# A change to a kernel

A Trainium2 kernel in Tile for eight cores. Each change is traced through the code before it is run; then its result is given, and at the end why.

## The inputs

From the reference program:

~~~python
D_MODEL = 1024
BATCH = 1
SEQ = 512
DEPTH = 1
H_A = 8
DQK_A = D_MODEL // 16
DV_A = D_MODEL // 8
QK_A = H_A * DQK_A
V_A = H_A * DV_A
CHUNK = 64
CONV_K = 4
H_B = 8
HD_B = D_MODEL // 8
W_B = H_B * HD_B
QBLK = 128
D_FF = 4 * D_MODEL
EPS = 1e-6
IN_SIZES = (QK_A, QK_A, V_A, V_A, H_A, H_A, W_B, W_B, W_B, D_MODEL, D_MODEL)
IN_COLS = sum(IN_SIZES)
kernel_name = "hybrid_mlstm_stickbreaking_block"
_drawn_inputs = setup_float32
def setup_float32(seed: int = 0) -> dict:
    key = jax.random.key(0)
    ks = jax.random.split(key, 15)
    n = jax.random.normal
    f32 = jnp.float32
    x = n(ks[0], (BATCH, SEQ, D_MODEL), f32)
    norm_mix_g = 1.0 + 0.1 * n(ks[1], (DEPTH, D_MODEL), f32)
    w_in = n(ks[2], (DEPTH, D_MODEL, IN_COLS), f32) * D_MODEL ** -0.5
    b_if = jnp.concatenate([0.5 * n(ks[3], (DEPTH, H_A), f32),
                            3.0 + 0.5 * n(ks[4], (DEPTH, H_A), f32)], axis=-1)
    b_gate = 0.02 * n(ks[5], (DEPTH, 2 * D_MODEL), f32)
    conv_w = n(ks[6], (DEPTH, CONV_K, 2 * QK_A), f32) * CONV_K ** -0.5
    mlstm_norm_g = 1.0 + 0.1 * n(ks[7], (DEPTH, V_A), f32)
    sb_q_norm_g = 1.0 + 0.1 * n(ks[8], (DEPTH, HD_B), f32)
    sb_k_norm_g = 1.0 + 0.1 * n(ks[9], (DEPTH, HD_B), f32)
    w_out = n(ks[10], (DEPTH, D_MODEL, D_MODEL), f32) * D_MODEL ** -0.5
    norm_mlp_g = 1.0 + 0.1 * n(ks[11], (DEPTH, D_MODEL), f32)
    w_up = n(ks[12], (DEPTH, D_MODEL, D_FF), f32) * D_MODEL ** -0.5
    w_down = n(ks[13], (DEPTH, D_FF, D_MODEL), f32) * D_FF ** -0.5
    return {"x": x, "norm_mix_g": norm_mix_g, "w_in": w_in, "b_if": b_if, "b_gate": b_gate,
            "conv_w": conv_w, "mlstm_norm_g": mlstm_norm_g, "sb_q_norm_g": sb_q_norm_g,
            "sb_k_norm_g": sb_k_norm_g, "w_out": w_out, "norm_mlp_g": norm_mlp_g,
            "w_up": w_up, "w_down": w_down}
def setup_float32(seed=0):
    import zlib
    import numpy as np
    out = dict(_drawn_inputs(seed))
    spreads = {}
    factors = {'b_gate': 8.0, 'sb_q_norm_g': 3.372, 'sb_k_norm_g': 3.151}
    for name, (base, spread) in spreads.items():
        noise = np.random.default_rng([zlib.crc32(name.encode()), seed]).standard_normal(out[name].shape)
        drawn = base * np.exp(spread * noise) if base else spread * noise
        out[name] = __import__('jax').numpy.asarray(drawn.astype(out[name].dtype))
    for name, factor in factors.items():
        out[name] = (out[name] * factor).astype(out[name].dtype)
    return out
def setup_inputs():
    return {k: jnp.asarray(v).astype(jnp.bfloat16) for k, v in setup_float32(0).items()}
~~~

## The kernel

This version passes the check below.

~~~python
import math
from contextlib import ExitStack
from concourse import bass, mybir
from concourse.replica_groups import get_hbm_peer
BF = mybir.dt.bfloat16
F32 = mybir.dt.float32
AF = mybir.ActivationFunctionType
OP = mybir.AluOpType
GROUPS = [list(range(8))]
ET = mybir.EngineType
AX = ("core_a", "core_b", "hbm")
EPS = 1e-6
BIG = 1.0e30
def input_shard_spec():
    return {
        "mlstm_norm_g": (None, AX),
        "w_up": (None, None, "hbm"),
    }
def bc(ap, shape):
    return ap.to_broadcast(shape)
def kernel(tc, ins, outs):
    nc = tc.nc
    PE, ACT, DVE, GP, SP = nc.tensor, nc.scalar, nc.vector, nc.gpsimd, nc.sync
    x_d = ins["x"][0]
    w_in = ins["w_in"][0].rearrange("(k p) c -> p k c", p=128)
    out = outs[0][0]
    pid = SP.partition_id()
    gpid = GP.partition_id()
    with (
        tc.sbuf_pool(name="sb", bufs=1) as sb,
        tc.psum_pool(name="ps", bufs=1) as psp,
        ExitStack() as stack,
    ):
        def S(shape, dt, name, tag=None):
            return sb.tile(shape, dt, name=name, tag=tag or name)
        def P(shape, name, b):
            return psp.tile(shape, F32, name=name, tag="b%d" % b, bufs=1)
        x_sb = S([128, 4, 1024], BF, "x_sb")
        wtok = S([128, 8, 514], BF, "wtok")
        def wload(dst, off):
            SP.dma_start(out=dst, in_=w_in[:, :, bass.ds(pid * 128 + off, 128)])
        for i in range(4):
            SP.dma_start(out=x_sb[:, i, :], in_=x_d[i * 128:(i + 1) * 128, :])
        wload(wtok[:, :, 256:384], 3088)
        vrow1 = S([8, 128], BF, "vrow1")
        ACT.dma_start(out=vrow1[:], in_=ins["norm_mix_g"][0].rearrange("(k p) -> k p", p=128))
        vrowA = S([2, 128], BF, "vrowA")
        vrowB = S([1, 128], BF, "vrowB")
        vrowC = S([6, 128], BF, "vrowC")
        bif = S([128, 2], BF, "bif")
        SP.dma_start(out=vrowA[0:1, :], in_=ins["sb_q_norm_g"][:, :])
        SP.dma_start(out=vrowA[1:2, :], in_=ins["sb_k_norm_g"][:, :])
        wfe = S([128, 8, 512], BF, "wfe")
        w16 = S([128, 8, 16], BF, "w16")
        SP.dma_start(out=vrowB[:], in_=ins["mlstm_norm_g"][:, :])
        SP.dma_start(out=w16[:], in_=w_in[:, :, 3072:3088])
        wload(wtok[:, :, 384:512], 4112)
        SP.dma_start(out=wfe[:, :, 0:64], in_=w_in[:, :, bass.ds(pid * 64, 64)])
        SP.dma_start(out=wfe[:, :, 64:128], in_=w_in[:, :, bass.ds(pid * 64 + 512, 64)])
        wload(wtok[:, :, 0:128], 1024)
        wload(wtok[:, :, 128:256], 5136)
        wload(wfe[:, :, 128:256], 2048)
        wload(wfe[:, :, 256:384], 6160)
        wload(wfe[:, :, 384:512], 7184)
        half = nc.s_assert_within(pid & 1, 0, 1)
        other = nc.s_assert_within((pid + 1) & 1, 0, 1)
        vrowD = S([4, 128], BF, "vrowD")
        gm_v = ins["norm_mlp_g"][0].rearrange("(c s k p) -> c s k p", c=2, s=2, p=128)
        for c in range(2):
            SP.dma_start(out=vrowD[2 * c:2 * c + 2, :], in_=gm_v[c, bass.ds(half, 1)].rearrange("s k p -> (s k) p"))
        wout = S([128, 8, 512], BF, "wout")
        wo_v = ins["w_out"][0].rearrange("(k p) c -> p k c", p=128)
        for c in range(2):
            SP.dma_start(out=wout[:, :, c * 256:c * 256 + 256], in_=wo_v[:, :, bass.ds(half * 256 + c * 512, 256)])
        wup = S([128, 8, 2048], BF, "wup")
        wu_v = ins["w_up"][0].rearrange("(c s k p) n -> p c s k n", c=2, s=2, p=128)
        wdn = S([128, 2, 32, 256], BF, "wdn")
        wd_v = ins["w_down"][0].rearrange("(s k p) c -> p s k c", s=2, p=128)
        def load_up(side, k, a, b):
            src = wu_v[:, k // 2, bass.ds((half, other)[side], 1), k % 2, a:b]
            SP.dma_start(out=wup[:, side * 4 + k, a:b], in_=src.rearrange("p s n -> p (s n)"))
        def load_down(c, side, a, n):
            src = wd_v[:, bass.ds((half, other)[side], 1), a:a + n, bass.ds(half * 256 + c * 512, 256)]
            SP.dma_start(out=wdn[:, c, side * 16 + a:side * 16 + a + n], in_=src.rearrange("p s k c -> p (s k) c"))
        for k in range(4):
            load_up(0, k, 0, 2048)
        for k in range(2):
            load_up(1, k, 0, 2048)
        load_up(1, 2, 0, 1024)
        man = tc.manual_schedule(engines={ET.PE, ET.Activation, ET.DVE, ET.Pool, ET.SP})
        stack.enter_context(man)
        ones_b = S([128, 128], BF, "ones_b")
        DVE.memset(ones_b[:], 1.0)
        negh = S([128, 8], F32, "negh")
        DVE.memset(negh[:], -0.5)
        warm = S([128, 512], BF, "warm")
        DVE.memset(warm[:], 0.0)
        zer = S([128, 512], F32, "zer")
        DVE.memset(zer[:], 0.0)
        negones = S([128, 128], BF, "negones")
        DVE.memset(negones[:], -1.0)
        vaug = S([128, 4, 129], BF, "vaug")
        DVE.memset(vaug[:, :, 128:129], 1.0)
        qkp = S([128, 515], BF, "qkp")
        DVE.memset(qkp[:, 0:3], 0.0)
        ident = S([128, 128], BF, "ident")
        GP.affine_select(out=ident[:], in_=ones_b[:], pattern=[[-1, 128]], compare_op=OP.is_equal, fill=0.0, base=0, channel_multiplier=1)
        GP.dma_start(out=bif[:], in_=ins["b_if"][:, :].rearrange("o (t h) -> o t h", t=2)[:, :, bass.ds(gpid, 1)].rearrange("o t h -> o (t h)").to_broadcast([128, 2]))
        GP.dma_start(out=vrowC[2:6, 0:64], in_=ins["conv_w"][0][:, bass.ds(gpid * 64, 64)])
        GP.dma_start(out=vrowC[2:6, 64:128], in_=ins["conv_w"][0][:, bass.ds(gpid * 64 + 512, 64)])
        GP.dma_start(out=vrowC[0:2, :], in_=ins["b_gate"][0].rearrange("(t c) -> t c", t=2)[:, bass.ds(gpid * 128, 128)])
        yrecv = S([128, 2, 8, 64], BF, "yrecv")
        junk = S([128, 1024], BF, "junk")
        junk2 = S([128, 128], BF, "junk2")
        ACT.activation(out=junk2[:, 0:8], in_=negh[:], func=AF.Softplus)
        def warmup(n, b, cols=512):
            wp = P([128, 512], "warm_ps", b)
            for _ in range(n):
                PE.matmul(wp[:, 0:cols], lhsT=warm[:, 0:128], rhs=warm[:, 0:cols], start=True, stop=True)
        warmup(4, 5)
        vp1 = P([128, 8], "vp1", 5)
        PE.matmul(vp1[:], lhsT=vrow1[:], rhs=ident[0:8, 0:8], start=True, stop=True)
        vc1 = S([128, 8], F32, "vc1")
        hT = S([128, 8, 512], BF, "hT")
        ss = S([128, 4], F32, "ss")
        rx = S([128, 4], F32, "rx")
        vb = S([128, 4, 128], BF, "vb")
        qkn = S([128, 4, 2, 128], BF, "qkn")
        gts = S([128, 4, 2], F32, "gts")
        ssq = S([128, 2, 4], F32, "ssq")
        rq = S([128, 2, 4], F32, "rq")
        qkT = S([128, 2, 512], BF, "qkT")
        gqk = S([128, 2], F32, "gqk")
        vc = S([128, 24], F32, "vc")
        tmx = S([128, 4], F32, "tmx")
        epst = S([128, 4], F32, "epst")
        rxb16 = S([128, 4], BF, "rxb16")
        rxb = S([128, 512], BF, "rxb")
        hN = S([128, 8, 512], BF, "hN")
        u_b = S([128, 128], BF, "u_b")
        ident_f = S([128, 128], F32, "ident_f")
        neg_l = S([128, 128], BF, "neg_l")
        mbig = S([128, 128], F32, "mbig")
        x_own = S([128, 512], BF, "x_own")
        pqs = [P([128, 258], "pq", 2 + i) for i in range(4)]
        tps = {}
        def sumsq(i):
            ACT.activation(out=junk[:], in_=x_sb[:, i, :], func=AF.Square, scale=1.0 / 32, accum_out=ss[:, i:i + 1])
            GP.tensor_scalar(tmx[:, i:i + 1], ss[:, i:i + 1], EPS, None, op0=OP.add)
            GP.tensor_tensor(rx[:, i:i + 1], tmx[:, i:i + 1], negh[:, 0:1], op=OP.pow)
        def xtrans(i):
            for hf in range(2):
                tp = P([128, 4, 128], "tp", hf + 6 * (i % 2))
                tps[i, hf] = tp
                for kk in range(4):
                    k = hf * 4 + kk
                    PE.matmul(tp[:, kk, :], lhsT=x_sb[:, i, k * 128:(k + 1) * 128], rhs=ident[:], start=True, stop=True)
        def xevac(i, hf):
            tp = tps[i, hf]
            dst = hT[:, hf * 4:hf * 4 + 4, i * 128:(i + 1) * 128]
            if (i, hf) == (3, 1):
                for kk in range(4):
                    ACT.activation(out=hT[:, 4 + kk, i * 128:(i + 1) * 128], in_=tp[:, kk, :], func=AF.Copy, scale=vc1[:, 4 + kk:5 + kk])
            else:
                DVE.tensor_tensor(dst, tp[:], bc(vc1[:, hf * 4:hf * 4 + 4].unsqueeze(2), [128, 4, 128]), op=OP.mult)
        def proj(i, t):
            ts = slice(i * 128, (i + 1) * 128)
            sl = slice(0, 128) if t == 0 else slice(128, 258)
            for k in range(8):
                PE.matmul(pqs[i][:, sl], lhsT=hT[:, k, ts], rhs=wtok[:, k, 256 + sl.start:256 + sl.stop], start=(k == 0 and t == 0), stop=(k == 7), skip_group_check=True)
            ACT.activation(out=junk2[:], in_=pqs[i][:, t * 128:(t + 1) * 128], func=AF.Square, scale=128.0 ** -0.5, accum_out=ssq[:, t, i:i + 1])
        def qkpow(t, a, b):
            GP.tensor_tensor(rq[:, t, a:b], ssq[:, t, a:b], epst[:, a:b], op=OP.add)
            GP.tensor_tensor(rq[:, t, a:b], rq[:, t, a:b], negh[:, a:b], op=OP.pow)
        def qkscale(i):
            DVE.tensor_tensor(qkn[:, i, :, :], pqs[i][:, 0:256].rearrange("p (a b) -> p a b", a=2), bc(rq[:, :, i:i + 1], [128, 2, 128]), op=OP.mult)
        def qktrans(i2, b):
            q = P([128, 2, 2, 128], "qkT_ps", b)
            for i in range(2):
                for t in range(2):
                    PE.matmul(q[:, t, i, :], lhsT=qkn[:, 2 * i2 + i, t, :], rhs=ident[:], start=True, stop=True)
            DVE.tensor_tensor(qkT[:, :, i2 * 256:(i2 + 1) * 256], q[:].rearrange("p t i b -> p t (i b)"), bc(gqk[:].unsqueeze(2), [128, 2, 256]), op=OP.mult)
        for i in range(4):
            sumsq(i)
        DVE.tensor_copy(vc1[:], vp1[:])
        for i in range(4):
            xtrans(i)
            xevac(i, 0)
            xevac(i, 1)
        proj(0, 0)
        proj(1, 0)
        for t in range(2):
            GP.tensor_copy(wtok[:, :, 512 + t:513 + t], w16[:, :, bass.ds(gpid + 8 * t, 1)])
        GP.affine_select(out=u_b[:], in_=ones_b[:], pattern=[[1, 128]], compare_op=OP.is_ge, fill=0.0, base=0, channel_multiplier=-1)
        proj(2, 0)
        proj(3, 0)
        DVE.tensor_copy(rxb16[:], rx[:])
        DVE.tensor_scalar(epst[:], tmx[:], EPS, None, op0=OP.mult)
        rxp = P([128, 512], "rxp", 1)
        for i in range(4):
            PE.matmul(rxp[:, i * 128:(i + 1) * 128], lhsT=bc(rxb16[:, i:i + 1], [128, 128]), rhs=ident[:], start=True, stop=True)
        ACT.activation(out=rxb[:], in_=rxp[:], func=AF.Copy)
        vps = P([128, 32], "vps", 0)
        PE.matmul(vps[:, 0:2], lhsT=vrowA[:], rhs=ident[0:2, 0:2], start=True, stop=True, skip_group_check=True)
        PE.matmul(vps[:, 2:8], lhsT=vrowC[:], rhs=ident[0:6, 0:6], start=False, stop=True, skip_group_check=True)
        PE.matmul(vps[:, 20:21], lhsT=vrowB[:], rhs=ident[0:1, 0:1], start=False, stop=True, skip_group_check=True)
        DVE.tensor_copy(gqk[:, 0:1], vps[:, 0:1])
        DVE.tensor_scalar(gqk[:, 1:2], vps[:, 1:2], 128.0 ** -0.5, None, op0=OP.mult)
        DVE.tensor_copy(vc[:, 9:15], vps[:, 2:8])
        DVE.tensor_copy(vc[:, 4:5], vps[:, 20:21])
        DVE.tensor_copy(ident_f[:], ident[:])
        def norm_h(a, b):
            for k in range(a, b):
                DVE.tensor_tensor(hN[:, k, :], hT[:, k, :], rxb[:], op=OP.mult)
        norm_h(0, 2)
        GP.affine_select(out=neg_l[:], in_=negones[:], pattern=[[-1, 128]], compare_op=OP.is_ge, fill=0.0, base=0, channel_multiplier=1)
        GP.affine_select(out=mbig[:], in_=zer[:, 0:128], pattern=[[1, 128]], compare_op=OP.is_ge, fill=BIG, base=0, channel_multiplier=-1)
        qkpow(0, 0, 4)
        GP.tensor_tensor(hN[:, 7, :], hT[:, 7, :], rxb[:], op=OP.mult)
        hbias = S([128, 2], F32, "hbias")
        DVE.tensor_scalar(hbias[:], vc[:, 9:11], 0.5, None, op0=OP.mult)
        spf = S([128, 9], F32, "spf")
        sph = S([128, 2, 2, 4], BF, "sph")
        DVE.memset(spf[:, 0:1], 0.0)
        def gate_pre(i):
            DVE.scalar_tensor_tensor(gts[:, i, :], in0=pqs[i][:, 256:258], scalar=rx[:, i:i + 1], in1=bif[:], op0=OP.mult, op1=OP.add)
        for i in range(4):
            proj(i, 1)
            if i % 2 == 1:
                qkpow(1, i - 1, i + 1)
        gate_pre(0)
        norm_h(2, 4)
        gate_pre(1)
        norm_h(4, 6)
        gate_pre(2)
        gate_pre(3)
        ACT.activation(out=spf[:, 1:5], in_=gts[:, :, 1], func=AF.Softplus, scale=-1.0)
        norm_h(6, 7)
        DVE.tensor_tensor_scan(spf[:, 5:9], spf[:, 0:4], zer[:, 0:4], 0.0, op0=OP.add, op1=OP.add)
        spc = spf[:, 1:9].rearrange("p (a b) -> p a b", a=2)
        qkscale(0)
        qkscale(1)
        DVE.tensor_copy(sph[:, :, 0], spc)
        DVE.tensor_tensor(sph[:, :, 1], spc, sph[:, :, 0], op=OP.subtract)
        qkscale(2)
        qkscale(3)
        pqk = P([128, 512], "pqk", 6)
        for k in range(8):
            PE.matmul(pqk[:], lhsT=wfe[:, k, 0:128], rhs=hN[:, k, :], start=(k == 0), stop=(k == 7))
        ACT.activation(out=qkp[:, 3:515], in_=pqk[:], func=AF.Copy)
        cacc = S([128, 512], F32, "cacc")
        cp = [cacc] + [S([128, 512], F32, "cp%d" % j) for j in range(1, 4)]
        for j in range(4):
            ACT.activation(out=cp[j][:], in_=qkp[:, j:j + 512], func=AF.Copy, scale=vc[:, 11 + j:12 + j])
        GP.tensor_tensor(cp[0][:], cp[0][:], cp[1][:], op=OP.add)
        pvs = {}
        def vproj(i, ks=range(8)):
            if i % 2 == 0 and ks[0] == 0:
                pvs[i // 2] = P([128, 2, 256], "pv", 7 - i // 2)
            pv = pvs[i // 2]
            for k in ks:
                PE.matmul(pv[:, i % 2, :], lhsT=hN[:, k, i * 128:(i + 1) * 128], rhs=wtok[:, k, 0:256], start=(k == 0), stop=(k == 7))
        def vevac(i2):
            pv = pvs[i2]
            DVE.tensor_copy(vaug[:, 2 * i2:2 * i2 + 2, 0:128], pv[:, :, 0:128])
            if i2 == 0:
                vbevac(0)
        def vbevac(i2):
            DVE.tensor_scalar(vb[:, 2 * i2:2 * i2 + 2, :], pvs[i2][:, :, 128:256], 0.5, None, op0=OP.mult)
        vproj(0, range(4))
        qktrans(0, 0)
        vproj(0, range(4, 8))
        qktrans(1, 4)
        pBt = P([128, 512], "pBt", 6)
        pB = pBt[:, 0:8]
        for h in range(2):
            PE.matmul(pB, lhsT=(u_b, ones_b)[h][:], rhs=sph[:, h].rearrange("p a b -> p (a b)"), start=(h == 0), stop=(h == 1), skip_group_check=True)
        pb = S([128, 4], F32, "pb")
        cc_ = S([128, 4], F32, "c_s")
        c16 = S([128, 4], BF, "c16")
        c32 = S([128, 4], F32, "c32")
        DVE.tensor_reduce(out=pb[:], in_=pB.rearrange("p (a b) -> p b a", a=2), op=OP.add, axis=mybir.AxisListType.X)
        DVE.tensor_tensor(cc_[:], gts[:, :, 0], pb[:], op=OP.add)
        DVE.tensor_copy(c16[:], cc_[:])
        DVE.tensor_scalar(c32[:], cc_[:], -math.log(32.0), None, op0=OP.add)
        vproj(1)
        OFF = [0, 512, 1024, 896]
        Z = [P([128, 512], "z0", 1), P([128, 512], "z1", 2), P([128, 512], "z2", 3)]
        zv = [Z[0][:, 0:512], Z[1][:, 0:384], Z[2][:, 0:256], Z[1][:, 384:512]]
        sp = S([128, 1280], BF, "sp")
        at = S([128, 1280], BF, "at")
        wt = S([128, 1280], BF, "wt")
        pt = S([128, 1280], BF, "pt")
        def blk(t, j, a=0, n=None):
            return t[:, OFF[j] + a:OFF[j] + (512 - 128 * j if n is None else a + n)]
        for j in (0, 1, 3, 2):
            PE.matmul(zv[j], lhsT=qkT[:, 1, j * 128:(j + 1) * 128], rhs=qkT[:, 0, j * 128:512], start=(j != 3), stop=False, skip_group_check=True)
        pcb = P([128, 512], "pcb", 5)
        for j in range(4):
            PE.matmul(pcb[:, j * 128:(j + 1) * 128], lhsT=bc(c16[:, j:j + 1], [128, 128]), rhs=ident[:], start=True, stop=True)
        vevac(0)
        DVE.tensor_tensor(cp[2][:], cp[2][:], cp[3][:], op=OP.add)
        DVE.tensor_tensor(cp[0][:], cp[0][:], cp[2][:], op=OP.add)
        mb = S([128, 512], F32, "mb")
        DVE.tensor_tensor_scan(mb[:], pcb[:], zer[:], 0.0, op0=OP.max, op1=OP.max)
        mdg = S([128, 4, 128], F32, "mdg")
        for a, b, z in ((0, 512, Z[0][:]), (512, 1024, Z[1][:]), (1024, 1280, Z[2][:, 0:256])):
            ACT.activation(out=sp[:, a:b], in_=z, func=AF.Softplus)
        h2r = S([128, 4, 128], BF, "h2r")
        uR = S([128, 2050], BF, "uR")
        NP = 2
        CW = 512 // NP
        grecv = [S([128, 8, CW], BF, "gr%d" % c) for c in range(NP)]
        cc = stack.enter_context(tc.collective(replica_groups=GROUPS, shared_outs=[yrecv[:], h2r[:], uR[:]] + [g[:] for g in grecv], sems=10))
        def causal(t):
            for j in (0, 1, 3, 2):
                GP.affine_select(out=blk(t, j, 0, 128), in_=blk(t, j, 0, 128), pattern=[[1, 128]], compare_op=OP.is_gt, fill=0.0, base=0, channel_multiplier=-1)
        causal(sp)
        GP.tensor_tensor(mdg[:], mb[:].rearrange("p (a b) -> p a b", a=4), bc(mbig[:].unsqueeze(1), [128, 4, 128]), op=OP.add)
        th2 = S([128, 512], BF, "th2")
        ACT.activation(out=th2[:], in_=cacc[:], func=AF.Tanh, scale=0.5)
        vproj(2)
        for j in range(4):
            n = 512 - 128 * j
            PE.matmul(zv[j], lhsT=neg_l[:], rhs=blk(sp, j), start=False, stop=(j == 3), skip_group_check=True)
            for j2 in range(j + 1, 4):
                PE.matmul(zv[j][:, (j2 - j) * 128:n], lhsT=negones[:], rhs=blk(sp, j2), start=False, stop=(j2 == 3), skip_group_check=True)
        qk2 = S([64, 2, 512], BF, "qk2")
        for t, a, b in ((0, 0, 512), (1, 0, 128), (1, 128, 512)):
            DVE.scalar_tensor_tensor(qk2[:, t, a:b], in0=th2[64 * t:64 * t + 64, a:b], scalar=1.0, in1=cacc[64 * t:64 * t + 64, a:b], op0=OP.add, op1=OP.mult)
        em = S([128, 4], F32, "em")
        mdx = S([128, 4, 128], F32, "mdx")
        GP.tensor_tensor(mdx[:], mb[:].rearrange("p (a b) -> p a b", a=4), bc(ident_f[:].unsqueeze(1), [128, 4, 128]), op=OP.mult)
        xu = nc.s_assert_within(gpid * 2 - (gpid & 1), 0, 13)
        for c in range(2):
            GP.tensor_copy(x_own[:, c * 256:c * 256 + 256], x_sb[:].rearrange("p i (u f) -> p (i u) f", f=256)[:, bass.ds(xu + 2 * c, 1), :].rearrange("p a b -> p (a b)"))
        for j in range(3):
            ACT.activation(out=blk(wt, j, 128, 384 - 128 * j), in_=mb[:, (j + 1) * 128:512], func=AF.Exp, scale=-1.0, bias=c32[:, j:j + 1])
        for j in (0, 1, 3, 2):
            ACT.activation(out=blk(wt, j, 0, 128), in_=mdg[:, j, :], func=AF.Exp, scale=-1.0, bias=c32[:, j:j + 1])
        for a, b, z in ((0, 512, Z[0][:]), (512, 1024, Z[1][:]), (1024, 1280, Z[2][:, 0:256])):
            ACT.activation(out=at[:, a:b], in_=z, func=AF.Exp)
        causal(at)
        vproj(3)
        vevac(1)
        def gate(t, b, lo=0, hi=512):
            pt_ = P([128, hi - lo], "pgate", b)
            qs = slice(lo, hi)
            for k in range(8):
                PE.matmul(pt_[:], lhsT=wfe[:, k, 128 * (t + 1):128 * (t + 2)], rhs=hN[:, k, qs], start=(k == 0), stop=(k == 7))
            ACT.activation(out=tg[:, t, qs], in_=pt_[:], func=AF.Tanh, scale=0.5, bias=hbias[:, t - 1:t])
        g0 = P([128, 512], "g0", 7)
        def gate0(ks):
            for k in ks:
                PE.matmul(g0[:], lhsT=wfe[:, k, 128:256], rhs=hN[:, k, :], start=(k == 0), stop=(k == 7))
        gate0(range(1))
        tg = S([128, 3, 512], BF, "tg")
        s_ps = [P([128, 512], "s0", 0), P([128, 512], "s1", 4), P([128, 512], "s2", 5)]
        sv = [s_ps[0][:, 0:512], s_ps[1][:, 0:384], s_ps[2][:, 0:256], s_ps[1][:, 384:512]]
        for j in (0, 1, 3, 2):
            PE.matmul(sv[j], lhsT=qk2[:, 1, j * 128:(j + 1) * 128], rhs=qk2[:, 0, j * 128:512], start=True, stop=True, skip_group_check=True)
        for a, b, z in ((0, 512, s_ps[0][:]), (512, 1024, s_ps[1][:]), (1024, 1280, s_ps[2][:, 0:256])):
            DVE.tensor_tensor(pt[:, a:b], z, wt[:, a:b], op=OP.mult)
        vbevac(1)
        g4 = S([128, 1], F32, "g4")
        DVE.tensor_scalar(g4[:], vc[:, 4:5], 0.25, None, op0=OP.mult)
        DVE.tensor_reduce(out=em[:], in_=mdx[:], op=OP.add, axis=mybir.AxisListType.X)
        GP.tensor_tensor(em[:], pb[:], em[:], op=OP.subtract)
        gate0(range(1, 8))
        ACT.activation(out=tg[:, 0, :], in_=g0[:], func=AF.Tanh, scale=0.5)
        ACT.activation(out=em[:], in_=em[:], func=AF.Exp)
        numb = S([128, 4, 128], BF, "numb")
        ssn = S([128, 4], F32, "ssn")
        dd = S([128, 4], F32, "dd")
        d2 = S([128, 4], F32, "d2")
        rn = S([128, 4], F32, "rn")
        dgn = S([128, 4, 128], BF, "dgn")
        npss = []
        for i2 in range(2):
            nps = P([128, 2, 256], "nps", (6, 0)[i2])
            npss.append(nps)
            for ii in range(2):
                i = i2 * 2 + ii
                for j in range(i + 1):
                    PE.matmul(nps[:, ii, 0:129], lhsT=blk(pt, j, (i - j) * 128, 128), rhs=vaug[:, j, :], start=(j == 0), stop=(j == i))
            DVE.tensor_copy(numb[:, 2 * i2:2 * i2 + 2, :], nps[:, :, 0:128])
            for ii in range(2):
                i = i2 * 2 + ii
                ACT.activation(out=junk2[:], in_=numb[:, i, :], func=AF.Square, scale=128.0 ** -0.5, accum_out=ssn[:, i:i + 1])
            den = nps[:, :, 128:129].rearrange("p a b -> p (a b)")
            sl = slice(2 * i2, 2 * i2 + 2)
            DVE.tensor_tensor(dd[:, sl], den, em[:, sl], op=OP.max)
            DVE.scalar_tensor_tensor(dd[:, sl], in0=den, scalar=-1.0, in1=dd[:, sl], op0=OP.mult, op1=OP.max)
            DVE.scalar_tensor_tensor(d2[:, sl], in0=dd[:, sl], scalar=EPS, in1=dd[:, sl], op0=OP.mult, op1=OP.mult)
            GP.tensor_tensor(rn[:, sl], ssn[:, sl], d2[:, sl], op=OP.add)
            GP.tensor_tensor(rn[:, sl], rn[:, sl], negh[:, 0:2], op=OP.pow)
        gate(1, 4)
        gto = S([128, 512], BF, "gto")
        DVE.tensor_scalar(gto[:], tg[:, 0, :], 1.0, g4[:], op0=OP.add, op1=OP.mult)
        for i in range(4):
            DVE.tensor_scalar(dgn[:, i, :], ident[:], rn[:, i:i + 1], None, op0=OP.mult)
        ga = S([128, 512], BF, "ga")
        DVE.scalar_tensor_tensor(ga[:], in0=tg[:, 1, :], scalar=1.0, in1=gto[:], op0=OP.add, op1=OP.mult)
        yb_ps = P([128, 512], "yb_ps", 1)
        for j in range(4):
            PE.matmul(yb_ps[:, j * 128:512], lhsT=vb[:, j, :], rhs=blk(at, j), start=(j == 0), stop=(j == 3), skip_group_check=True)
        def halves(ap):
            return ap.rearrange("p (g q t) -> p q g t", g=4, q=2)
        def gate2(q, b):
            pt_ = P([128, 4, 64], "pgate", b)
            for k in range(8):
                PE.matmul(pt_[:], lhsT=wfe[:, k, 384:512], rhs=halves(hN[:, k, :])[:, q], start=(k == 0), stop=(k == 7))
            ACT.activation(out=tg2[:, q], in_=pt_[:], func=AF.Tanh, scale=0.5, bias=hbias[:, 1:2])
        tg2 = S([128, 2, 4, 64], BF, "tg2")
        gate2(0, 5)
        ya_ps = P([128, 512], "ya_ps", 2)
        for i in range(4):
            PE.matmul(ya_ps[:, i * 128:(i + 1) * 128], lhsT=numb[:, i, :], rhs=dgn[:, i, :], start=True, stop=True)
        t1 = S([128, 2, 4, 64], BF, "t1")
        t2 = S([128, 2, 4, 64], BF, "t2")
        yah = S([128, 4, 64], BF, "yah")
        ysend = S([128, 2, 8, 64], BF, "ysend")
        for q in range(2):
            if q == 0:
                DVE.tensor_tensor(t1[:, 0], halves(ya_ps[:])[:, 0], halves(ga[:])[:, 0], op=OP.mult)
                ACT.activation(out=yah[:], in_=halves(ya_ps[:])[:, 1], func=AF.Copy)
                GP.tensor_tensor(t1[:, 1], yah[:], halves(ga[:])[:, 1], op=OP.mult)
                gate2(1, 3)
            DVE.scalar_tensor_tensor(t2[:, q], in0=tg2[:, q], scalar=1.0, in1=halves(yb_ps[:])[:, q], op0=OP.add, op1=OP.mult)
            k, a = ((6, 1024), (7, 0))[q]
            DVE.tensor_copy(wup[0:1, k, a:a + 1], t1[0:1, q, 0, 0:1])
            load_up(1, k - 4, a, 2048)
            DVE.tensor_tensor(ysend[:, q].rearrange("p (g h) t -> p g h t", h=2), bc(t1[:, q].unsqueeze(2), [128, 4, 2, 64]), bc(t2[:, q].unsqueeze(2), [128, 4, 2, 64]), op=OP.add)
            inc = cc.remote_dma_broadcast_einops(yrecv[:, q], ysend[:, q], remote_sem=cc.sems[q], rearrange="R p S f -> S p R f")
            cc.wait_inc(cc.sems[q], inc, acquire=[yrecv[:, q]])
        load_down(0, 0, 0, 8)
        load_down(0, 0, 8, 8)
        h2 = S([128, 4, 128], BF, "h2")
        x2b = S([128, 4, 128], BF, "x2b")
        x2s = S([128, 4, 128], BF, "x2s")
        uS = S([128, 2050], BF, "uS")
        sqf = S([128, 4], F32, "sqf")
        r2 = S([128, 1], F32, "r2")
        x2h = S([128, 512], F32, "x2h")
        gsend = [S([128, CW], BF, "gs%d" % c) for c in range(NP)]
        outv = out.rearrange("(g p) (c n) -> p g c n", p=128, c=2)
        xps = [P([128, 2, 128], "x2ps", 6), P([128, 2, 128], "x2ps", 7)]
        for m in range(4):
            PE.matmul(xps[m // 2][:, m % 2, :], lhsT=x_own[:, m * 128:(m + 1) * 128], rhs=ident[:], start=(m % 2 == 0), stop=False, skip_group_check=True)
        gps = P([128, 4], "gps", 0)
        PE.matmul(gps[:], lhsT=vrowD[:], rhs=ident[0:4, 0:4], start=True, stop=True)
        ACT.activation(out=vc[:, 0:4], in_=gps[:], func=AF.Copy)
        warmup(4, 4)
        def pair(dst, src, sem):
            for arm in tc.SwitchCoreId([ET.Pool], n=128):
                p = get_hbm_peer(arm.pa)
                cc.remote_dma(dst, src, remote_sem=sem, pid=p.peer_pid, routing_id=p.peer_routing_id, dma_engine_mask=p.peer_dma_mask)
            cc.wait_inc(sem, 16, acquire=[dst])
        for q in range(2):
            for m in range(4):
                for rr in range(8):
                    PE.matmul(xps[m // 2][:, m % 2, q * 64:(q + 1) * 64], lhsT=wout[:, rr, m * 128:(m + 1) * 128], rhs=yrecv[:, q, rr, :], start=False, stop=(rr == 7 and q == 1), skip_group_check=True)
        for m2 in range(2):
            xp = xps[m2]
            ms = slice(2 * m2, 2 * m2 + 2)
            for m in (2 * m2, 2 * m2 + 1):
                DVE.tensor_scalar(h2[:, m, :], xp[:, m - 2 * m2, :], vc[:, m:m + 1], None, op0=OP.mult)
            ACT.activation(out=x2s[:, ms, :], in_=xp[:], func=AF.Square)
            ACT.activation(out=x2b[:, ms, :], in_=xp[:], func=AF.Copy)
        pair(h2r[:], h2[:], cc.sems[2])
        DVE.tensor_copy(wdn[0:1, 0, 16, 0:1], h2[0:1, 0, 0:1])
        load_down(0, 1, 0, 8)
        load_down(0, 1, 8, 8)
        load_down(1, 0, 0, 8)
        load_down(1, 0, 8, 8)
        ups = [P([128, 4, 128], "up", b) for b in (4, 0, 1, 2)]
        def up_part(f4, ks, src, k0):
            for ff in range(4):
                f = f4 * 4 + ff
                for k in ks:
                    PE.matmul(ups[f4][:, ff, :], lhsT=wup[:, k, f * 128:(f + 1) * 128], rhs=src[:, k - k0, :], start=(k == 0 and ff == 0), stop=(k == 7), skip_group_check=True)
        for k in range(4):
            up_part(0, (k,), h2, 0)
        for f4 in range(1, 4):
            up_part(f4, (0, 1, 2, 3), h2, 0)
        sq = P([128, 1], "sq", 5)
        for k in range(4):
            PE.matmul(sq[:], lhsT=x2s[:, k, :], rhs=ones_b[:, 0:1], start=(k == 0), stop=(k == 3))
        DVE.tensor_copy(sqf[:, 0:1], sq[:])
        DVE.tensor_copy(uS[:, 2048:2049], sqf[:, 0:1])
        DVE.tensor_tensor(uS[:, 2049:2050], sqf[:, 0:1], uS[:, 2048:2049], op=OP.subtract)
        xt = P([128, 4, 128], "xt", 3)
        for mm in range(4):
            PE.matmul(xt[:, mm, :], lhsT=x2b[:, mm, :], rhs=ident[:], start=True, stop=True)
        ACT.activation(out=x2h[:], in_=xt[:].rearrange("p a b -> p (a b)"), func=AF.Copy)
        for f4 in range(4):
            up_part(f4, (4, 5, 6, 7), h2r, 4)
            rl = sb.tile([128, 512], F32, name="rl", tag="rl", bufs=2)
            ACT.activation(out=rl[:], in_=ups[f4][:].rearrange("p a b -> p (a b)"), func=AF.Relu)
            DVE.tensor_tensor(uS[:, f4 * 512:(f4 + 1) * 512], rl[:], rl[:], op=OP.mult)
            if f4 % 2 == 1:
                us = slice(f4 * 512 - 512, 2050 if f4 == 3 else 1024)
                pair(uR[:, us], uS[:, us], cc.sems[3 + f4 // 2])
                if f4 == 1:
                    DVE.tensor_copy(wdn[0:1, 1, 16, 0:1], uS[0:1, 1023:1024])
                    load_down(1, 1, 0, 4)
                else:
                    DVE.tensor_copy(wdn[0:1, 1, 20, 0:1], uS[0:1, 2047:2048])
                    load_down(1, 1, 4, 4)
                    load_down(1, 1, 8, 8)
        cols = ((0, 0, 256), (1, 0, 128), (1, 128, 256))
        dns = [P([128, b - a], "dn", bank) for (c, a, b), bank in zip(cols, (6, 7, 3))]
        def down(n, side):
            src = (uS, uR)[side]
            c, a, b = cols[n]
            for f in range(16):
                PE.matmul(dns[n][:], lhsT=src[:, f * 128:(f + 1) * 128], rhs=wdn[:, c, side * 16 + f, a:b], start=(f == 0 and side == 0), stop=(f == 15 and side == 1))
        down(0, 0)
        DVE.tensor_tensor(sqf[:, 1:2], uR[:, 2048:2049], uR[:, 2049:2050], op=OP.add)
        DVE.tensor_tensor(sqf[:, 2:3], sqf[:, 0:1], sqf[:, 1:2], op=OP.add)
        DVE.tensor_scalar(r2[:], sqf[:, 2:3], 1.0 / 1024, EPS, op0=OP.mult, op1=OP.add)
        DVE.reciprocal(r2[:], r2[:])
        def scale(n):
            c, a, b = cols[n]
            DVE.scalar_tensor_tensor(gsend[c][:, a:b], in0=dns[n][:], scalar=r2[:], in1=x2h[:, c * CW + a:c * CW + b], op0=OP.mult, op1=OP.add)
        def finish(c, parts, sem0):
            for n, (a, b) in enumerate(parts):
                inc = cc.remote_dma_broadcast_einops(grecv[c][a:b], gsend[c][a:b], remote_sem=cc.sems[sem0 + n], repeat="R p f -> S p R f")
                cc.wait_inc(cc.sems[sem0 + n], inc, acquire=[grecv[c][a:b]])
            for (a, b), eng in zip(parts, (SP, ACT, SP)):
                eng.dma_start(out=outv[a:b, :, c, :], in_=grecv[c][a:b].rearrange("p (g h) f -> p g (h f)", h=2))
        down(0, 1)
        scale(0)
        finish(0, ((0, 64), (64, 128)), 5)
        down(1, 0)
        down(2, 0)
        for n in (1, 2):
            down(n, 1)
            scale(n)
        finish(1, ((0, 64), (64, 96), (96, 128)), 7)
~~~

## The check

Each version is built for the chip and then run in the instruction-level simulator with its race detector on. The run must end, and the outputs must be finite and agree with the reference within bounds. A version can fail by a data race, a semaphore race, a deadlock, NaN or inf, wrong values, a read of memory that it has not written, or a refusal by the build. The simulator fills memory that was never written with NaN and refuses most reads of bytes that still belong to an earlier tile. Tile gives a tile its slot at its first write; tiles of one tag take their slots in the order in which the code first writes them, while other ready work may be reordered; a deadlock over slots is found when the kernel is built.

## Change 1, to the kernel above

~~~diff
--- before.py
+++ after.py
@@ -86,7 +86,6 @@
             load_up(0, k, 0, 2048)
         for k in range(2):
             load_up(1, k, 0, 2048)
-        load_up(1, 2, 0, 1024)
         man = tc.manual_schedule(engines={ET.PE, ET.Activation, ET.DVE, ET.Pool, ET.SP})
         stack.enter_context(man)
         ones_b = S([128, 128], BF, "ones_b")
@@ -109,7 +108,8 @@
         GP.dma_start(out=vrowC[2:6, 0:64], in_=ins["conv_w"][0][:, bass.ds(gpid * 64, 64)])
         GP.dma_start(out=vrowC[2:6, 64:128], in_=ins["conv_w"][0][:, bass.ds(gpid * 64 + 512, 64)])
         GP.dma_start(out=vrowC[0:2, :], in_=ins["b_gate"][0].rearrange("(t c) -> t c", t=2)[:, bass.ds(gpid * 128, 128)])
-        yrecv = S([128, 2, 8, 64], BF, "yrecv")
+        TQ = ((0, 48), (48, 96), (96, 128))
+        yrecv = [S([128, 8, b - a], BF, "yr%d" % q) for q, (a, b) in enumerate(TQ)]
         junk = S([128, 1024], BF, "junk")
         junk2 = S([128, 128], BF, "junk2")
         ACT.activation(out=junk2[:, 0:8], in_=negh[:], func=AF.Softplus)
@@ -311,7 +311,7 @@
         NP = 2
         CW = 512 // NP
         grecv = [S([128, 8, CW], BF, "gr%d" % c) for c in range(NP)]
-        cc = stack.enter_context(tc.collective(replica_groups=GROUPS, shared_outs=[yrecv[:], h2r[:], uR[:]] + [g[:] for g in grecv], sems=10))
+        cc = stack.enter_context(tc.collective(replica_groups=GROUPS, shared_outs=[h2r[:], uR[:]] + [y[:] for y in yrecv] + [g[:] for g in grecv], sems=11))
         def causal(t):
             for j in (0, 1, 3, 2):
                 GP.affine_select(out=blk(t, j, 0, 128), in_=blk(t, j, 0, 128), pattern=[[1, 128]], compare_op=OP.is_gt, fill=0.0, base=0, channel_multiplier=-1)
@@ -343,31 +343,21 @@
         causal(at)
         vproj(3)
         vevac(1)
-        def gate(t, b, lo=0, hi=512):
-            pt_ = P([128, hi - lo], "pgate", b)
-            qs = slice(lo, hi)
-            for k in range(8):
-                PE.matmul(pt_[:], lhsT=wfe[:, k, 128 * (t + 1):128 * (t + 2)], rhs=hN[:, k, qs], start=(k == 0), stop=(k == 7))
-            ACT.activation(out=tg[:, t, qs], in_=pt_[:], func=AF.Tanh, scale=0.5, bias=hbias[:, t - 1:t])
         g0 = P([128, 512], "g0", 7)
         def gate0(ks):
             for k in ks:
                 PE.matmul(g0[:], lhsT=wfe[:, k, 128:256], rhs=hN[:, k, :], start=(k == 0), stop=(k == 7))
         gate0(range(1))
-        tg = S([128, 3, 512], BF, "tg")
+        tg = S([128, 512], BF, "tg")
         s_ps = [P([128, 512], "s0", 0), P([128, 512], "s1", 4), P([128, 512], "s2", 5)]
         sv = [s_ps[0][:, 0:512], s_ps[1][:, 0:384], s_ps[2][:, 0:256], s_ps[1][:, 384:512]]
         for j in (0, 1, 3, 2):
             PE.matmul(sv[j], lhsT=qk2[:, 1, j * 128:(j + 1) * 128], rhs=qk2[:, 0, j * 128:512], start=True, stop=True, skip_group_check=True)
         for a, b, z in ((0, 512, s_ps[0][:]), (512, 1024, s_ps[1][:]), (1024, 1280, s_ps[2][:, 0:256])):
             DVE.tensor_tensor(pt[:, a:b], z, wt[:, a:b], op=OP.mult)
-        vbevac(1)
-        g4 = S([128, 1], F32, "g4")
-        DVE.tensor_scalar(g4[:], vc[:, 4:5], 0.25, None, op0=OP.mult)
         DVE.tensor_reduce(out=em[:], in_=mdx[:], op=OP.add, axis=mybir.AxisListType.X)
         GP.tensor_tensor(em[:], pb[:], em[:], op=OP.subtract)
-        gate0(range(1, 8))
-        ACT.activation(out=tg[:, 0, :], in_=g0[:], func=AF.Tanh, scale=0.5)
+        gate0(range(1, 6))
         ACT.activation(out=em[:], in_=em[:], func=AF.Exp)
         numb = S([128, 4, 128], BF, "numb")
         ssn = S([128, 4], F32, "ssn")
@@ -384,6 +374,9 @@
                 for j in range(i + 1):
                     PE.matmul(nps[:, ii, 0:129], lhsT=blk(pt, j, (i - j) * 128, 128), rhs=vaug[:, j, :], start=(j == 0), stop=(j == i))
             DVE.tensor_copy(numb[:, 2 * i2:2 * i2 + 2, :], nps[:, :, 0:128])
+        gate0(range(6, 8))
+        for i2 in range(2):
+            nps = npss[i2]
             for ii in range(2):
                 i = i2 * 2 + ii
                 ACT.activation(out=junk2[:], in_=numb[:, i, :], func=AF.Square, scale=128.0 ** -0.5, accum_out=ssn[:, i:i + 1])
@@ -394,45 +387,74 @@
             DVE.scalar_tensor_tensor(d2[:, sl], in0=dd[:, sl], scalar=EPS, in1=dd[:, sl], op0=OP.mult, op1=OP.mult)
             GP.tensor_tensor(rn[:, sl], ssn[:, sl], d2[:, sl], op=OP.add)
             GP.tensor_tensor(rn[:, sl], rn[:, sl], negh[:, 0:2], op=OP.pow)
-        gate(1, 4)
+        vbevac(1)
+        g4 = S([128, 1], F32, "g4")
+        DVE.tensor_scalar(g4[:], vc[:, 4:5], 0.25, None, op0=OP.mult)
+        ACT.activation(out=tg[:], in_=g0[:], func=AF.Tanh, scale=0.5)
         gto = S([128, 512], BF, "gto")
-        DVE.tensor_scalar(gto[:], tg[:, 0, :], 1.0, g4[:], op0=OP.add, op1=OP.mult)
-        for i in range(4):
-            DVE.tensor_scalar(dgn[:, i, :], ident[:], rn[:, i:i + 1], None, op0=OP.mult)
         ga = S([128, 512], BF, "ga")
-        DVE.scalar_tensor_tensor(ga[:], in0=tg[:, 1, :], scalar=1.0, in1=gto[:], op0=OP.add, op1=OP.mult)
+        def tv(ap, q, g=4):
+            return ap.rearrange("p (g t) -> p g t", g=g)[:, :, TQ[q][0]:TQ[q][1]]
+        def fl(ap, q, lo=0):
+            a, b = TQ[q]
+            return ap[:, 4 * a + lo * (b - a):4 * b]
+        def pv3(ap, q):
+            return fl(ap, q).rearrange("p (g t) -> p g t", g=4)
+        tgs = [S([128, 512], BF, "tgs%d" % t) for t in range(2)]
+        gps2 = [P([128, 512], "pg1", 4), P([128, 512], "pg2", 5)]
         yb_ps = P([128, 512], "yb_ps", 1)
-        for j in range(4):
-            PE.matmul(yb_ps[:, j * 128:512], lhsT=vb[:, j, :], rhs=blk(at, j), start=(j == 0), stop=(j == 3), skip_group_check=True)
-        def halves(ap):
-            return ap.rearrange("p (g q t) -> p q g t", g=4, q=2)
-        def gate2(q, b):
-            pt_ = P([128, 4, 64], "pgate", b)
+        ya_ps = P([128, 512], "ya_ps", 2)
+        t1 = S([128, 512], BF, "t1")
+        t2 = S([128, 512], BF, "t2")
+        ysend = [S([128, 8, b - a], BF, "ys%d" % q) for q, (a, b) in enumerate(TQ)]
+        def gate(t, q):
             for k in range(8):
-                PE.matmul(pt_[:], lhsT=wfe[:, k, 384:512], rhs=halves(hN[:, k, :])[:, q], start=(k == 0), stop=(k == 7))
-            ACT.activation(out=tg2[:, q], in_=pt_[:], func=AF.Tanh, scale=0.5, bias=hbias[:, 1:2])
-        tg2 = S([128, 2, 4, 64], BF, "tg2")
-        gate2(0, 5)
-        ya_ps = P([128, 512], "ya_ps", 2)
+                PE.matmul(fl(gps2[t], q), lhsT=wfe[:, k, 128 * (t + 2):128 * (t + 3)], rhs=tv(hN[:, k, :], q), start=(k == 0), stop=(k == 7), skip_group_check=True)
+            ACT.activation(out=fl(tgs[t], q), in_=fl(gps2[t], q), func=AF.Tanh, scale=0.5, bias=hbias[:, t:t + 1])
+        def yb(q):
+            for j in range(4):
+                PE.matmul(fl(yb_ps, q, j), lhsT=vb[:, j, :], rhs=tv(blk(at, j), q, 4 - j), start=(j == 0), stop=(j == 3), skip_group_check=True)
+        def dgns(i2):
+            for i in (2 * i2, 2 * i2 + 1):
+                DVE.tensor_scalar(dgn[:, i, :], ident[:], rn[:, i:i + 1], None, op0=OP.mult)
+        def gas(q):
+            DVE.scalar_tensor_tensor(pv3(ga, q), in0=pv3(tgs[0], q), scalar=1.0, in1=tv(gto[:], q), op0=OP.add, op1=OP.mult)
+        def t1s(q):
+            DVE.tensor_tensor(pv3(t1, q), tv(ya_ps[:], q), pv3(ga, q), op=OP.mult)
+        def t2s(q):
+            DVE.scalar_tensor_tensor(fl(t2, q), in0=fl(tgs[1], q), scalar=1.0, in1=fl(yb_ps, q), op0=OP.add, op1=OP.mult)
+        ups_gated = (((2, 0, 1024),), ((2, 1024, 1536),), ((2, 1536, 2048), (3, 0, 2048)))
+        def send(q):
+            n = TQ[q][1] - TQ[q][0]
+            for k, a, b in ups_gated[q]:
+                DVE.tensor_copy(wup[0:1, 4 + k, a:a + 1], fl(t1, q)[0:1, 0:1])
+                load_up(1, k, a, b)
+            DVE.tensor_tensor(ysend[q][:].rearrange("p (g h) t -> p g h t", h=2), bc(pv3(t1, q).unsqueeze(2), [128, 4, 2, n]), bc(pv3(t2, q).unsqueeze(2), [128, 4, 2, n]), op=OP.add)
+            inc = cc.remote_dma_broadcast_einops(yrecv[q][:], ysend[q][:], remote_sem=cc.sems[(0, 1, 10)[q]], rearrange="R p S f -> S p R f")
+            cc.wait_inc(cc.sems[(0, 1, 10)[q]], inc, acquire=[yrecv[q][:]])
+        gate(0, 0)
+        yb(0)
+        gate(1, 0)
+        gate(0, 1)
+        yb(1)
+        dgns(0)
+        DVE.tensor_scalar(gto[:], tg[:], 1.0, g4[:], op0=OP.add, op1=OP.mult)
+        gas(0)
+        dgns(1)
+        t2s(0)
         for i in range(4):
             PE.matmul(ya_ps[:, i * 128:(i + 1) * 128], lhsT=numb[:, i, :], rhs=dgn[:, i, :], start=True, stop=True)
-        t1 = S([128, 2, 4, 64], BF, "t1")
-        t2 = S([128, 2, 4, 64], BF, "t2")
-        yah = S([128, 4, 64], BF, "yah")
-        ysend = S([128, 2, 8, 64], BF, "ysend")
-        for q in range(2):
-            if q == 0:
-                DVE.tensor_tensor(t1[:, 0], halves(ya_ps[:])[:, 0], halves(ga[:])[:, 0], op=OP.mult)
-                ACT.activation(out=yah[:], in_=halves(ya_ps[:])[:, 1], func=AF.Copy)
-                GP.tensor_tensor(t1[:, 1], yah[:], halves(ga[:])[:, 1], op=OP.mult)
-                gate2(1, 3)
-            DVE.scalar_tensor_tensor(t2[:, q], in0=tg2[:, q], scalar=1.0, in1=halves(yb_ps[:])[:, q], op0=OP.add, op1=OP.mult)
-            k, a = ((6, 1024), (7, 0))[q]
-            DVE.tensor_copy(wup[0:1, k, a:a + 1], t1[0:1, q, 0, 0:1])
-            load_up(1, k - 4, a, 2048)
-            DVE.tensor_tensor(ysend[:, q].rearrange("p (g h) t -> p g h t", h=2), bc(t1[:, q].unsqueeze(2), [128, 4, 2, 64]), bc(t2[:, q].unsqueeze(2), [128, 4, 2, 64]), op=OP.add)
-            inc = cc.remote_dma_broadcast_einops(yrecv[:, q], ysend[:, q], remote_sem=cc.sems[q], rearrange="R p S f -> S p R f")
-            cc.wait_inc(cc.sems[q], inc, acquire=[yrecv[:, q]])
+        gate(1, 1)
+        gate(0, 2)
+        yb(2)
+        gate(1, 2)
+        t1s(0)
+        send(0)
+        for q in (1, 2):
+            gas(q)
+            t1s(q)
+            t2s(q)
+            send(q)
         load_down(0, 0, 0, 8)
         load_down(0, 0, 8, 8)
         h2 = S([128, 4, 128], BF, "h2")
@@ -450,16 +472,15 @@
         gps = P([128, 4], "gps", 0)
         PE.matmul(gps[:], lhsT=vrowD[:], rhs=ident[0:4, 0:4], start=True, stop=True)
         ACT.activation(out=vc[:, 0:4], in_=gps[:], func=AF.Copy)
-        warmup(4, 4)
         def pair(dst, src, sem):
             for arm in tc.SwitchCoreId([ET.Pool], n=128):
                 p = get_hbm_peer(arm.pa)
                 cc.remote_dma(dst, src, remote_sem=sem, pid=p.peer_pid, routing_id=p.peer_routing_id, dma_engine_mask=p.peer_dma_mask)
             cc.wait_inc(sem, 16, acquire=[dst])
-        for q in range(2):
+        for q, (a, b) in enumerate(TQ):
             for m in range(4):
                 for rr in range(8):
-                    PE.matmul(xps[m // 2][:, m % 2, q * 64:(q + 1) * 64], lhsT=wout[:, rr, m * 128:(m + 1) * 128], rhs=yrecv[:, q, rr, :], start=False, stop=(rr == 7 and q == 1), skip_group_check=True)
+                    PE.matmul(xps[m // 2][:, m % 2, a:b], lhsT=wout[:, rr, m * 128:(m + 1) * 128], rhs=yrecv[q][:, rr, :], start=False, stop=(rr == 7 and q == 2), skip_group_check=True)
         for m2 in range(2):
             xp = xps[m2]
             ms = slice(2 * m2, 2 * m2 + 2)
~~~

### Trace

1. The diff in order.
   - The ungated `load_up(1, 2, 0, 1024)` goes.
   - `yrecv` becomes three tiles of widths 48, 48, 32 from `TQ`.
   - `shared_outs` lists them; `sems` goes from 10 to 11.
   - The old `gate` goes; `tg` shrinks to `[128, 512]`.
   - `vbevac(1)` and `g4` leave the place before the `em` reduction; `gate0(range(1, 8))` is split into `range(1, 6)` and `range(6, 8)`.
   - The `nps` loop splits: matmuls and `numb` copies first, statistics in a second loop.
   - `vbevac(1)`, `g4` and the `tg` activation now follow both loops.
   - New helpers tile the gates (banks 4, 5), `yb_ps` (bank 1), `ya_ps` (bank 2), `t1`, `t2`, `ysend` by thirds.
   - Sends use semaphores 0, 1, 10; the remaining `wup` loads are gated per third.
   - `warmup(4, 4)` goes; the `wout` loop runs over `TQ`.

2. Does `wup` stay fully loaded? Side 1 is rows 4 to 7. Rows 4 and 5 come from `for k in range(2)`. `ups_gated` gives row 6 columns 0–1024 at q=0, 1024–1536 at q=1, 1536–2048 at q=2, and row 7 columns 0–2048 at q=2. Every column is covered before `up_part(f4, (4, 5, 6, 7), h2r, 4)`. Each one-element `tensor_copy` into `wup` is overwritten by the load that follows, a write-after-write that Tile tracks. Closed.

3. Semaphores. The sends take `(0, 1, 10)[q]`; `pair` uses 2, 3, 4; `finish` uses 5, 6 and then 7, 8, 9. Eleven semaphores give indices 0 to 10, each used for one transfer. No sharing arises.

4. Shapes at q=0, q=1, q=2. `fl` gives columns 0–192, 192–384, 384–512, that is four groups of 48, 48 and 32 tokens. `tv(hN[:, k, :], q)` is `[128, 4, n]`, the same 4n elements. For `yb(1)` with j=3, `fl(yb_ps, 1, 3)` is columns 192+144=336 to 384, 48 wide; `tv(blk(at, 3), 1, 1)` is `[128, 1, 48]`. For q=2, j=1: 384+32=416 to 512 is 96, and `tv(blk(at, 1), 2, 3)` is 3 × 32 = 96. `ysend` is `[128, 8, n]`, viewed as `[128, 4, 2, n]`, and both broadcast inputs match it. Consistent.

5. Does a `start=True` for a later third destroy an earlier one in the same bank? The Trainium skill's PSUM page says that `first_mm` clears bits over the bank and leaves data. In `gate(t, q)` the eight matmuls of third q finish their accumulation before third q+1 starts in that bank, since PE issue order is program order and matmuls complete in order. `yb(q)` runs j=0 to 3 before `yb(q+1)`, and j=0 covers the whole third. Sums stand. While PE writes third 1 of `gps2[0]`, the ACT read of third 0 lies in the same bank; it is one tile, and Tile serialises two engines on one bank within a tensor.

6. The split of `gate0`: `g0` sits alone in bank 7, k=0, then 1–5, then 6–7, with start at 0 and stop at 7; the `nps` matmuls between them go to banks 6 and 0. The accumulation bits of bank 7 are untouched. The `tg` activation now comes after `gate0(range(6, 8))`. Data-wise it is sound.

7. The moved `vbevac(1)`. It is
   `DVE.tensor_scalar(vb[:, 2 * i2:2 * i2 + 2, :], pvs[i2][:, :, 128:256], 0.5, None, op0=OP.mult)`
   with i2=1, so it reads `pvs[1]`. That tile is made by `pvs[i // 2] = P([128, 2, 256], "pv", 7 - i // 2)` at i=2: bank 7 − 1 = 6, tag `b6`, `bufs=1`. `vproj(2)` and `vproj(3)` write it; `vevac(1)` reads columns 0–128 and, because `if i2 == 0` guards the call, does not run `vbevac(1)`. So the last reader of `pvs[1]` is the moved call.

8. Who writes tag `b6` next? `nps = P([128, 2, 256], "nps", (6, 0)[i2])` with i2=0 is bank 6, tag `b6`. Its first write is the PE matmul `nps[:, 0, 0:129]` with i=0, j=0. With one buffer, that write gets its slot only after `pvs[1]` is released, and a release depends on all accessors of the tile. Can anything else supply the slot? `bufs=1` in `P` says no.

9. The order of DVE after the change:
   - `pt` multiplies, three of them;
   - `tensor_reduce` into `em`;
   - `DVE.tensor_copy(numb[:, 0:2, :], nps[:, :, 0:128])`, for bank 6;
   - the copy for i2=1, bank 0;
   - `dd` and `d2` operations for both halves;
   - `vbevac(1)`.
   
   The `numb` copy for i2=0 needs the bank-6 matmuls. These need `pvs[1]` released. That release needs `vbevac(1)`, which stands behind the `numb` copy on DVE. This is a cycle: PE waits for DVE's later instruction, and DVE waits for PE.

10. Could DVE run `vbevac(1)` early? Its data is ready once `vproj(3)` ends. But the section is under `tc.manual_schedule(engines={ET.PE, ET.Activation, ET.DVE, ET.Pool, ET.SP})`, which lists DVE, so the written order is the queue order on that engine as the code has it; and the Trainium skill says that VectorE is strict FIFO. Before the change `vbevac(1)` stood ahead of the `nps` loop, so the slot was freed first. Only if the schedule still moved ready DVE work would the cycle open. The printed lines show none.

11. The other slots, for comparison. Bank 7: `g0` follows `pvs[0]`, whose last read is `vbevac(0)` inside `vevac(0)`, earlier on DVE; open. Bank 0: the second `nps` follows `s0`, read by the first `pt` multiply; open. Bank 4 and bank 5: `gps2` follows `s1` and `s2`, read by the `pt` multiplies. Bank 1 follows `Z[0]`, last read by the `at` exponential. Bank 2 follows `Z[1]`, likewise. Bank 7 again: `xps[1]` follows `g0`, read by the `tg` activation, which sits ahead. Bank 4 again: `ups[0]` follows `pg1`. None of these has a reader behind its successor's consumer.

12. The rest of the changed arithmetic. `t1s` reads one PSUM tensor, `ya_ps`, with `ga` in SBUF; `t2s` reads `yb_ps` with `tgs[1]` in SBUF. Each takes one PSUM input on VectorE, which is legal. GpSimd touches no PSUM; the old `yah` path is gone with its names. In the output projection, `xps` columns a to b accumulate onto the residual written with `start` at m even, and `stop` now comes at `rr == 7 and q == 2`. No second fault appears.

13. Weighing. The one finding is the bank-6 slot cycle of steps 7 to 10: `pvs[1]` is held by `vbevac(1)`, written behind a copy that needs the next tile of the same tag. It does not depend on timing, and slot deadlocks are found when the kernel is built. A deadlock is the forecast; the remaining doubt is only whether ready DVE work is allowed ahead of written order.

Verdict before the run: it deadlocks (chance of passing: 5 in 100).

### Result

The version deadlocked.

~~~text
concourse.bass_interp.DeadlockException: Deadlock detected!
Tile nps_593 (needed by I-594, InstMatmult from kernel.py::375) is waiting for a slot of tag 'b6' of pool 'ps' (bufs=1); all of that tag's slots are held by pv_496.
If the tiles on a line above must be live at the same time, raise bufs= for their tag or give some of them another tag.
Core 0, ins I-595, InstMatmult from kernel.py::375 deadlocked waiting for instruction I-594, InstMatmult from kernel.py::375 to start in instruction I-595
Core 0, ins I-596, InstMatmult from kernel.py::375 deadlocked waiting for instruction I-594, InstMatmult from kernel.py::375 to start in instruction I-596
Core 0, ins I-597, InstTensorCopy from kernel.py::376 deadlocked waiting for instruction I-594, InstMatmult from kernel.py::375 to complete in instruction I-597
Core 0, ins I-597, InstTensorCopy from kernel.py::376 deadlocked waiting for instruction I-596, InstMatmult from kernel.py::375 to complete in instruction I-597
Core 0, ins I-603, InstMatmult from kernel.py::375 deadlocked waiting for instruction I-602, InstMatmult from concourse/kernel
~~~

## Trying a fix

Steps 8 and 9 found it: `nps_593`, needed by I-594, waits for tag `b6` held by `pv_496`, while I-597, the `numb` copy, waits for I-594 ahead of `vbevac(1)`. That read must return before the `nps` loop; its former place suffices. The message is cut after I-603.

~~~diff
--- before.py
+++ after.py
@@ -356,4 +356,5 @@
         for a, b, z in ((0, 512, s_ps[0][:]), (512, 1024, s_ps[1][:]), (1024, 1280, s_ps[2][:, 0:256])):
             DVE.tensor_tensor(pt[:, a:b], z, wt[:, a:b], op=OP.mult)
+        vbevac(1)
         DVE.tensor_reduce(out=em[:], in_=mdx[:], op=OP.add, axis=mybir.AxisListType.X)
         GP.tensor_tensor(em[:], pb[:], em[:], op=OP.subtract)
@@ -388,5 +389,4 @@
             GP.tensor_tensor(rn[:, sl], ssn[:, sl], d2[:, sl], op=OP.add)
             GP.tensor_tensor(rn[:, sl], rn[:, sl], negh[:, 0:2], op=OP.pow)
-        vbevac(1)
         g4 = S([128, 1], F32, "g4")
         DVE.tensor_scalar(g4[:], vc[:, 4:5], 0.25, None, op0=OP.mult)
~~~

`vbevac(1)` then needs only `vproj(3)`, which PE issues before the `nps` matmuls, so `pvs[1]` leaves bank 6 before DVE reaches the first `numb` copy. The move adds no tile and no SBUF or PSUM space. The remaining risk is a fault hidden behind the deadlock, in the thirds of `yb_ps` and the gates or in the three sends; their column counts and the other bank successions come out consistent, so a pass is likely. Chance of passing: 88 in 100.

The patched version passed the check.

The run confirms that the restored order frees the slot and that the simulator finds no second fault; the patched version was not run on a chip. The patch cures the fault for the check and gives up the later place of `vbevac(1)`. "That read must return before the `nps` loop" is too strong: by the code, and with the first `nps` left on tag `b6`, it need only precede the first `numb` copy on DVE, which is untested. "Needs only `vproj(3)`" omits `vproj(2)`.

## Why change 1 failed

The deciding rule is that the first write of a tile whose tag is full waits for the release of the holder, and the release waits for the holder's last reader. The message shows the wait for the slot; the reader and its place on DVE come from the code.

Before the change, `vbevac(1)` stood on DVE ahead of the `nps` loop, so its read depended on nothing that bank 6's next tile had to supply.

On a chip. The build stops while the instructions are being ordered, so no program exists and nothing reaches a chip.

The trace in hindsight. The forecast was right. Steps 7 to 9 decided it and hold. The message confirms the shared slot and the copy's wait on the matmuls; its printed part does not name `vbevac(1)`, whose place comes from the code. Step 10 rested on an inference, that `manual_schedule` keeps the written DVE order; the deadlock, and the pass once that one call was moved, bear it out. The trace named no second fault, and none showed. The patched version keeps the rest of the change, including the semaphores and the tiled gates, and the simulator passes it.

To carry over. When a change moves the last use of a pool tile later on an engine that keeps its written order, find the next tile that must take its slot. Check that no earlier instruction on that engine waits, directly or through other engines, for that tile's first write or for anything queued behind it.
